# A change to a kernel

A Trainium2 kernel in raw Bass. Each change is traced through the code before it is run; then its result is given, and at the end why.

## The inputs

From the reference program:

~~~python
D_MODEL = 2048
BATCH = 1
SEQ = 512
DEPTH = 1
DEC_BATCH = 8
DEC_SEQ = 1
PAST_LEN = 2048
PAGE_SIZE = 128
N_HEADS = 16
N_KV_HEADS = 2
HEAD_DIM = 64
GROUP = N_HEADS // N_KV_HEADS
ATTN_WIDTH = N_HEADS * HEAD_DIM
KV_WIDTH = N_KV_HEADS * HEAD_DIM
WINDOW = 128
BLOCK = WINDOW
ROPE_THETA = 10000.0
CONV_WIDTH = D_MODEL // 2
CONV_K = 3
D_FF = 5632
PLE_DIM = 256
RMS_EPS = 1e-6
IN_COLS = ATTN_WIDTH + 2 * KV_WIDTH + 3 * CONV_WIDTH + 2 * D_MODEL
kernel_name = "hybrid_swa_sink_shortconv_convffn_step"
_drawn_inputs = setup_inputs
def setup_inputs(seed: int = 0) -> dict:
    key = jax.random.key(seed)
    ks = jax.random.split(key, 26)
    f32 = jnp.float32
    def nrm(k, shape, scale=1.0):
        return jax.random.normal(k, shape, f32) * scale
    def gain(k):
        return 1.0 + 0.05 * jax.random.normal(k, (DEPTH, D_MODEL), f32)
    return {
        "x_prompt": nrm(ks[0], (BATCH, SEQ, D_MODEL)),
        "x_sample": nrm(ks[1], (DEC_BATCH, DEC_SEQ, D_MODEL)),
        "state_attn_k": nrm(ks[2], (DEPTH, DEC_BATCH, WINDOW, N_KV_HEADS, HEAD_DIM)),
        "state_attn_v": nrm(ks[3], (DEPTH, DEC_BATCH, WINDOW, N_KV_HEADS, HEAD_DIM)),
        "state_conv": nrm(ks[4], (DEPTH, DEC_BATCH, CONV_K - 1, CONV_WIDTH)),
        "state_ffn_conv": nrm(ks[5], (DEPTH, DEC_BATCH, CONV_K - 1, D_FF)),
        "p_prompt": nrm(ks[6], (DEPTH, BATCH, SEQ, PLE_DIM)),
        "p_sample": nrm(ks[7], (DEPTH, DEC_BATCH, DEC_SEQ, PLE_DIM)),
        "norm_mix_pre": gain(ks[8]),
        "norm_mix_post": gain(ks[9]),
        "norm_ffn_pre": gain(ks[10]),
        "norm_ffn_post": gain(ks[11]),
        "w_in": nrm(ks[12], (DEPTH, D_MODEL, IN_COLS), D_MODEL ** -0.5),
        "attn_sinks": nrm(ks[13], (DEPTH, N_HEADS), 0.5),
        "conv_w": nrm(ks[14], (DEPTH, CONV_K, CONV_WIDTH), CONV_K ** -0.5),
        "w_attn_branch": nrm(ks[15], (DEPTH, ATTN_WIDTH, D_MODEL), ATTN_WIDTH ** -0.5),
        "w_conv_branch": nrm(ks[16], (DEPTH, CONV_WIDTH, D_MODEL), CONV_WIDTH ** -0.5),
        "b_gate": nrm(ks[17], (DEPTH, 2, D_MODEL), 0.02),
        "w_o": nrm(ks[18], (DEPTH, D_MODEL, D_MODEL), D_MODEL ** -0.5),
        "w_ffn_up": nrm(ks[19], (DEPTH, D_MODEL, 2 * D_FF), D_MODEL ** -0.5),
        "ffn_conv_w": nrm(ks[20], (DEPTH, CONV_K, D_FF), CONV_K ** -0.5),
        "ffn_conv_b": nrm(ks[21], (DEPTH, D_FF), 0.02),
        "w_ffn_down": nrm(ks[22], (DEPTH, D_FF, D_MODEL), D_FF ** -0.5),
        "w_ple": nrm(ks[23], (DEPTH, PLE_DIM, D_MODEL), PLE_DIM ** -0.5),
        "w_ple_gate": nrm(ks[24], (DEPTH, D_MODEL, D_MODEL), D_MODEL ** -0.5),
    }
def setup_inputs(seed=0):
    import zlib
    import numpy as np
    out = dict(_drawn_inputs(seed))
    spreads = {}
    factors = {'attn_sinks': 8.0, 'b_gate': 8.0, 'ffn_conv_b': 5.062}
    for name, (base, spread) in spreads.items():
        noise = np.random.default_rng([zlib.crc32(name.encode()), seed]).standard_normal(out[name].shape)
        drawn = base * np.exp(spread * noise) if base else spread * noise
        out[name] = __import__('jax').numpy.asarray(drawn.astype(out[name].dtype))
    for name, factor in factors.items():
        out[name] = (out[name] * factor).astype(out[name].dtype)
    return out
~~~

## The kernel

This version passes the check below. Parts that the changes do not touch are left out, as marked.

~~~python
from contextlib import ExitStack
import concourse.bass as bass
from concourse import mybir
import numpy as np
P = 128
D = 2048
KD = D // P
TP, TS = 512, 8
T = TP + TS
HALF = T // 2
HD, NH, NKV, GRP = 64, 16, 2, 8
KA = NH * HD // P
# ... lines 13 to 59 left out
NCHAN = C_FCONVB + KF
def build(nc, sstream, x_in, p_in, chan_in, sinkp_in, sinks_in, cstate_in, fstate_in,
# ... lines 62 to 65 left out
    with ExitStack() as ctx:
# ... lines 67 to 74 left out
        XB = T * 4
# ... lines 76 to 177 left out
        chan = sub("chan", [P, NCHAN])
        ones = sub("ones", [P, P])
        rstd = sub("rstd", [P, T])
        sq_acc = at("sq_acc", [P, 2, HALF], o[0] - XB)
# ... lines 182 to 197 left out
        pair = [ctx.enter_context(nc.psum_tensor(f"pair{i}", [P, 2, 512], f32)) for i in range(4)]
        bank = [pair[2][:, 0, :], pair[2][:, 1, :], pair[3][:, 0, :], pair[3][:, 1, :]]
        def both(i):
            return pair[i][:, :, 0:HALF]
# ... lines 202 to 221 left out
        SPLIT = split_of(range(U_O))
# ... lines 223 to 225 left out
        PLE_S = len(SPLIT)
# ... lines 227 to 274 left out
        def sem(name):
            return ctx.enter_context(nc.semaphore(name))
# ... lines 277 to 389 left out
        def _(sp):
            def load(r, parts=(2, 0, 1, 3)):
                nk = DOWN_NK[2] if r_of(U_DOWN + 16) <= r < r_of(U_GATE) else KH
                for q in parts:
# ... lines 394 to 397 left out
                    elif r - 2 == R_PLE:
                        sp.wait_ge(v_lo_rdy, PLE_S + 2 * q + 2)
# ... lines 400 to 415 left out
            sp.dma_start(chan[:, :], chan_in).then_inc(chan_ready, 16)
# ... lines 417 to 608 left out
        def _(pe):
# ... lines 610 to 613 left out
            def square_sum():
                pe.wait_ge(sq_added, KD - 1)
                pe.wait_ge(pool_set, 3)
                for h in range(2):
                    mm = pe.matmul(pair[1][:, h, 0:HALF], ones[:, :],
                                   sqacc1[:, h * HALF:(h + 1) * HALF], start=True, stop=True)
                mm.then_inc(sum_ready, 1)
            for k in range(KD):
# ... lines 622 to 624 left out
                for n, w in enumerate(quarter_of(k)[:2]):
                    if k % KH == 0:
                        pe.wait_ge(s_rdy[0][2 * n + k // KH], 16)
                    for h in range(2):
                        mm = pe.matmul(pair[2 + n][:, h, 0:HALF], w[:, quarter_of(k)[2]], x_half(k, h),
                                       start=k == 0, stop=k == KD - 1, skip_group_check=True)
                mm.then_inc(kv_used, 1)
            def rotate(r):
# ... lines 633 to 642 left out
                for h in range(2):
                    mm = pe.matmul(pair[2][:, h, 0:HALF], rotm[:, :],
# ... lines 645 to 732 left out
            def bank_of(j, parity):
                a, b = banks[(parity, 3, parity, 2, parity, 3, parity)[j]]
                return pair[a][:, b, 0:HALF]
# ... lines 736 to 753 left out
            def plain_unit(s):
# ... lines 755 to 759 left out
                for k in range(nk * 2):
                    pe.wait_ge((h_rdy, None, h2_rdy, None, None, None, xn_rdy)[s],
                               (KD if s == S_GATE else 0) + k + 1)
                    for n, outs in enumerate((((0, 1), (1, 1)), ((0, 0), (1, 0)))):
# ... lines 764 to 766 left out
                        for h in range(2):
# ... lines 768 to 770 left out
                            mm = pe.matmul(pair[a][:, b, 0:HALF],
# ... lines 772 to 832 left out
                            k = h * kh + kk
                            for n, (wt, r) in enumerate(((v_hi, hi), (v_hi, lo), (v_lo, hi))):
                                mm = pe.matmul(out, wt[:, slot, kk * P:kk * P + P], r[:, k, :],
                                               start=j in (0, 1, 3) and k == 0 and n == 0,
                                               stop=k == nk - 1 and n == 2,
                                               skip_group_check=True)
                        mm.then_inc(v_used, 1)
                    if j in also:
                        also[j]()
            def units(s):
                u0, n, _ = SETS[s]
                first_unit(s)
                unit(s, u0 + 1, 1)
                with pe.Fori(0, n // 2 - 1) as c:
                    unit(s, 2 * c + (u0 + 2), 0)
                    unit(s, 2 * c + (u0 + 3), 1)
            def half_sum(count):
                pe.wait_ge(sq_h_added, count)
                for h in range(2):
                    mm = pe.matmul(pair[2][:, h, 0:HALF], ones[:, :], sq_acc[:, h, :],
                                   start=True, stop=True)
                mm.then_inc(sum_ready, 1)
            def ple_tile(t):
                acc = (3, 1, 0)[t % 3]
                if t == 0:
                    pe.wait_ge(p_split, KP)
                if t == 1:
                    pe.wait_ge(c11_out, U_UP)
                    pe.wait_ge(c12_out, U_UP)
                if t == 2:
                    pe.wait_ge(c21_out, U_UP)
                if t >= 3:
                    pe.wait_ge(ple_free, t - 2)
                i = t // 2
                if t % 2 == 0:
                    pe.wait_ge(v_lo_rdy, PLE_S + i + 1)
                for kk in range(KP):
                    w = slice((2 * (t % 2) + kk) * P, (2 * (t % 2) + kk + 1) * P)
                    for n, (wt, r) in enumerate(((v_hi, p_hi), (v_hi, p_lo), (v_lo, p_hi))):
                        for h in range(2):
                            mm = pe.matmul(pair[acc][:, h, 0:HALF], wt[:, (PLE_S + i) % 4, w],
                                           r[:, kk, h * HALF:(h + 1) * HALF],
                                           start=kk == 0 and n == 0, stop=kk == KP - 1 and n == 2)
                mm.then_inc(v_used if t % 2 else ple_done, 1)
            first_unit(0)
            for u in range(1, U_O):
                unit(0, u, u % 2, between(u))
            def branch_step(m, p, n):
                if isinstance(m, int) and m == 0:
                    pe.wait_ge(m_ready, 16)
                elif isinstance(m, int) and m == 1:
                    pe.wait_ge(a_rdy, 16)
                else:
                    pe.wait_ge(br_free, m - 1)
                if n:
                    pe.wait_ge(br_rdy, 2 * KA)
                for h in range(2):
                    pe.wait_ge(v_lo_rdy, 2 * m + (BR_S + h + 1))
                    slot = (BR_S + 2 * p + h) % 4
                    for kk in range(4):
                        k = 4 * h + kk
                        if isinstance(m, int) and m == 0:
                            pe.wait_ge(br_rdy, k + 1)
                        for i, (wt, r) in enumerate(((v_hi, br_hi[n]), (v_hi, br_lo[n]),
                                                     (v_lo, br_hi[n]))):
                            for half in range(2):
                                mm = pe.matmul(pair[2 + p][:, half, 0:HALF],
                                               wt[:, slot, kk * P:kk * P + P],
                                               r[:, k, half * HALF:(half + 1) * HALF],
                                               start=k == 0 and i == 0, stop=k == KA - 1 and i == 2)
                    mm.then_inc(v_used, 1)
            branch_step(0, 0, 0)
            branch_step(1, 1, 0)
            with pe.Fori(1, KA) as i:
                for p in range(2):
                    branch_step(2 * i + p, p, 0)
            with pe.Fori(KA, KD) as i:
                for p in range(2):
                    branch_step(2 * i + p, p, 1)
            units(1)
# ... lines 913 to 919 stand in the diff
                pe.wait_ge(xsq_ready, n + 1)
                for h in range(2):
                    mm = pe.matmul(pair[2][:, h, 0:HALF], ones[:, :],
# ... lines 923 to 936 stand in the diff
            def warm(func, n):
                nc.scalar.activation(table_out[:, n:n + 1], chan[:, 0:1], func)
            def root(n):
                act.wait_ge(inv_ready, n + 1)
                src = nv_a if n == 0 else nv_s
                nc.scalar.activation(rstd[:, :], src[:, :], ACT.Sqrt).then_inc(rstd_ready, 1)
            act.wait_ge(chan_ready, 16)
            for k in range(KD):
                act.wait_ge(x_part[[a <= k < b for a, b in X_PARTS].index(True)], 32)
                if k >= 2:
                    act.wait_ge(sq_added, max(k - 2, 1))
                nc.scalar.activation(two(sq_a[k % 2][:, :]), x_tile(k), ACT.Square)\
                  .then_inc(sq_ready, 1)
                nc.scalar.activation(x_tile(k), x_tile(k), ACT.Copy,
                                     scale=chan[:, C_MIXPRE + k:C_MIXPRE + k + 1]).then_inc(x_rdy, 1)
            warm(ACT.Sqrt, 0)
            root(0)
            warm(ACT.Sigmoid, 1)
            def v_high(n):
                if n >= len(SPLIT):
                    return
                if n >= 4:
                    act.wait_ge(v_used, used_by(n - 4) + 1)
                u, j, h = SPLIT[n]
                r, q, src = split_src(n)
                if q is None:
                    act.wait_ge({1: s1_done, 2: s2_done, 4: s3_done, 5: s4_done}[j], 2 * (u - earlier(u)) + h + 1)
                else:
                    act.wait_ge(s_rdy[r % 2][q], 16 * (r // 2 + 1))
                width = src.shape[1]
                nc.scalar.activation(v_hi[:, n % 4, 0:width], src, ACT.Copy).then_inc(v_hi_rdy, 1)
            def o_high(s, j):
                u0 = SETS[s][0]
                if s == 1 and j <= 4:
                    act.wait_ge(v_used, BR_H + (NBR if j < 4 else 2 * NBR))
                elif s == 2 and j == 0:
                    act.wait_ge(v_used, PLE_H + NPH)
                elif s:
                    act.wait_ge(v_used, h_of(u0 - 1, j, 1) + 1)
                if s == 2 and 1 <= j <= 4:
                    act.wait_ge(ple_stored[j - 1], 16)
                if s == 2 and j == 5:
                    act.wait_ge(sum_ready, 3)
                if s == S_GATE and j == 6:
                    act.wait_ge(y_stored[0], 32)
                for h in range(2):
                    if j in (1, 2, 4, 6):
                        act.wait_ge({1: t1_done, 2: t2_done, 4: t3_done, 6: t4_done}[j], 2 * s + h + 1)
                    elif 3 <= s <= 5:
                        act.wait_ge(f_in[{0: 0, 3: 2, 5: 3}[j]], 16 * (s - 2))
                    else:
                        act.wait_ge((h_rdy, merged_ready, h2_rdy, None, None, None, xn_rdy)[s],
                                    (KD if s == S_GATE else 0) + (4 * h + 4 if j == 0 else KH + 4 * h + 4))
                    nc.scalar.activation(o_hi[j][:, halves(s, h), :], raw_of(s, j)[:, halves(s, h), :],
                                         ACT.Copy).then_inc(o_hi_rdy, 1)
            def copied(u, j, dst, done):
                act.wait_ge(v_used, h_of(u, j, 1) + 1)
                a, b = ((0, u % 2), (1, 1), (0, u % 2))[j]
                nc.scalar.activation(dst, pair[a][:, b, 0:HALF], ACT.Copy).then_inc(done, 1)
            def first_unit(s, evac):
                u = SETS[s][0]
                nxt = s_of(u + 1, 0)
                o_high(s, 0)
                evac(u, 0)
                evac(u, 3)
                o_high(s, 1)
                evac(u, 5)
                o_high(s, 2)
                o_high(s, 3)
                o_high(s, 4)
                v_high(nxt)
                v_high(nxt + 1)
                o_high(s, 5)
                evac(u, 9)
                evac(u, 11)
                v_high(nxt + 2)
                v_high(nxt + 3)
            def plain_unit(s, d11, d12, d22, d21):
                u = SETS[s][0]
                nxt = s_of(u + 1, 0)
                for j in range(5):
                    o_high(s, j)
                v_high(nxt)
                v_high(nxt + 1)
                o_high(s, 5)
                act.wait_ge(v_used, h_of(u, 6, 1) + 1)
                for dst, (a, b), done in ((d11, (0, 1), c11_out), (d12, (1, 1), c12_out),
                                          (d22, (1, 0), c22_out), (d21, (0, 0), c21_out)):
                    if dst is not None:
                        nc.scalar.activation(dst, pair[a][:, b, 0:HALF], ACT.Copy).then_inc(done, 1)
                v_high(nxt + 2)
                v_high(nxt + 3)
            def unit(u, evac, ahead=14):
                n = s_of(u, 0)
                for i in range(14):
                    if (u, i // 2, i % 2) in place and s_of(u, i // 2, i % 2) + 4 < n + ahead:
                        v_high(s_of(u, i // 2, i % 2) + 4)
# ... lines 1034 to 1084 left out
            def sigmoid_g(u, n):
# ... lines 1086 to 1088 left out
                nc.scalar.activation(d_h[u % 2][:, n, :], d_h[u % 2][:, n, :], ACT.Sigmoid,
                                     bias=chan[:, C_BGATE + KD * n + i:C_BGATE + KD * n + i + 1])\
# ... lines 1091 to 1114 left out
            def conv_first(m):
                for n in range(2):
# ... lines 1117 to 1120 left out
                    nc.scalar.activation(cv[n][:, 0:TP], d_h[(U_CONV + 3 * m + 1) % 2][:, n, 0:TP],
                                         ACT.Copy, scale=chan[:, c:c + 1]).then_inc(cv_tap, 1)
# ... lines 1123 to 1133 left out
                  .then_inc(ss_exp, 1)
            def h_evac(u, i):
                d, k = d_h[u % 2], kind(u)
                if u and kind(u - 1) == "g" and i in (0, 1):
                    sigmoid_g(u - 1, i)
                if i == (0 if is_first(u) else 1):
                    if stores_before(u):
                        act.wait_ge(h_stored[u % 2], 16 * stores_before(u))
                    if k == "B":
                        act.wait_ge(z_rdy, 2 * ((u - U_CONV) // 3) + 2)
                    if U_CONV + 3 <= u <= U_SIG + 1 and kind(u - 2) == "u":
                        act.wait_ge(cv_rdy, 2 * ((u - 2 - U_CONV) // 3) + 1)
                    copied(u, 0, d[:, 0, 0:HALF], r1_out)
                if i == 3:
                    if U_CONV + 3 <= u <= U_SIG + 1 and kind(u - 2) == "u":
                        act.wait_ge(cv_rdy, 2 * ((u - 2 - U_CONV) // 3) + 2)
                    copied(u, 1, d[:, 1, HALF:T], r5_out)
                if i == 5:
                    copied(u, 2, d[:, 0, HALF:T], r2_out)
                if k == "B" and i == 2:
                    conv_first((u - U_CONV) // 3)
                if u == U_CONV + 3 and i == 4:
                    sample_scaled()
                if u == U_CONV + 3 and i == 7:
                    sample_exp()
                if u in TURN and i == 1:
                    turned(TURN[u])
                if u in TURN and i == 7:
                    attention_out(TURN[u])
                if u in ATT and i == 3:
                    exponentials(ATT[u])
                if u == LAST and i == 10:
                    turned(ATT[u])
                if u == LAST and i == 12:
                    attention_out(ATT[u])
            d = d_h[0]
            plain_unit(0, d[:, 0, 0:HALF], d[:, 0, HALF:T], d[:, 1, HALF:T], d[:, 1, 0:HALF])
            by(0, h_evac)
            def br_high(n, k):
                act.wait_ge(br_in[k // 2], 16 * n + 16)
                if n:
                    act.wait_ge(v_used, h_of(U_O - 1, 6, 1) + 1)
                nc.scalar.activation(br_hi[n][:, k, :], br_raw[n][:, k, :], ACT.Copy)\
                  .then_inc(br_hi_rdy, 1)
            for k in range(KA):
                if k == 0:
                    act.wait_ge(v_used, h_of(U_O - 1, 3, 1) + 1)
                br_high(0, k)
            v_high(BR_S + 2)
            v_high(BR_S + 3)
            sigmoid_g(U_O - 1, 0)
            sigmoid_g(U_O - 1, 1)
            warm(ACT.Sqrt, 2)
            for m in range(NBR):
                if m + 2 < NBR:
                    v_high(BR_S + 2 * m + 4)
                    v_high(BR_S + 2 * m + 5)
                if 4 <= m < 4 + KA:
                    br_high(1, m - 4)
            by(1, wo_evac)
            y_square(U_UP - 1, 2)
            y_square(U_UP - 1, 3)
            def ple_evac(t):
                if t % 2 == 0:
                    act.wait_ge(ple_done, t // 2 + 1)
                else:
                    act.wait_ge(v_used, PLE_H + t // 2 + 1)
                if t < 4:
                    act.wait_ge(v_used, h_of(U_UP - 1, 6, 1) + 1)
                nc.scalar.activation(two(ple_sb[:, t, :]), both((3, 1, 0)[t % 3]), ACT.Copy)\
                  .then_inc(ple_free, 1)
            def square_x(n):
                act.wait_ge(xn_rdy, n + 1)
                if n >= 4:
                    act.wait_ge(xsq_summed, n - 3)
                if n == 0:
                    act.wait_ge(v_used, h_of(U_UP - 1, 5, 1) + 1)
                nc.scalar.activation(sq_x[n % 4][:, :], y_sb[:, n, :], ACT.Square)\
                  .then_inc(xsq_ready, 1)
            for t in range(6):
# ... lines 1214 to 1227 stand in the diff
            ple_evac(14)
            ple_evac(15)
            warm(ACT.Gelu_apprx_tanh, 3)
            def gelu(t):
                act.wait_ge(fconv_ready, t + 1)
                if t:
                    act.wait_ge(f_ready, t)
                nc.scalar.activation(ge[:, :], fcv[:, :], ACT.Gelu_apprx_tanh,
                                     bias=chan[:, C_FCONVB + t:C_FCONVB + t + 1])\
                  .then_inc(gelu_ready, 1)
            def tap(t):
                u = U_UP + t
                act.wait_ge(c11_out, u + 1)
                act.wait_ge(c12_out, u + 1)
                nc.scalar.activation(fcv[:, 0:TP], fzb[t % 2][:, 0:TP], ACT.Copy,
                                     scale=chan[:, C_FCONVW + t:C_FCONVW + t + 1]).then_inc(conv_tap, 1)
            def up_evac(u, i):
                t = u - U_UP
                z = fzb[u % 2]
                if i == 0 and t:
                    tap(t - 1)
                if i == (0 if is_first(u) else 1):
                    if t >= 2:
                        act.wait_ge(fconv_ready, t - 1)
                    copied(u, 0, z[:, 2:2 + HALF], r1_out)
                if i == 3:
                    if t >= 2:
                        act.wait_ge(f_ready, t - 1)
                    copied(u, 1, g_half[u % 2][:, :], r5_out)
                if i == 4 and t:
                    gelu(t - 1)
                if i == 5:
                    copied(u, 2, z[:, 2 + HALF:2 + T], r2_out)
            act.wait_ge(x_stored[2], 16)
            act.wait_ge(x_stored[3], 16)
            act.wait_ge(h2_rdy, KD)
            plain_unit(2, fzb[0][:, 2:2 + HALF], fzb[0][:, 2 + HALF:2 + T], g_half[0][:, :], None)
            by(2, up_evac)
            def first_down(u, i):
                if u == U_DOWN and i == 0:
                    tap(KF - 1)
                if u == U_DOWN and i == 5:
                    gelu(KF - 1)
                y_evac(False, True)(u, i)
            by(3, first_down)
            warm(ACT.Sqrt, 4)
            by(4, y_evac(False, False))
            by(5, y_evac(True, False))
            y_square(U_GATE - 1, 2)
            y_square(U_GATE - 1, 3)
            root(3)
            warm(ACT.Sigmoid, 5)
            def d_of(u):
                return d_first if u == U_GATE else d_sb[u % 2]
            def sigmoid(u, n):
                act.wait_ge(c11_out if n == 0 else c22_out, u + 1)
                act.wait_ge(c12_out if n == 0 else c21_out, u + 1)
                d = d_of(u)
                nc.scalar.activation(d[:, n, :], d[:, n, :], ACT.Sigmoid).then_inc(sig_ready, 1)
            def gate_evac(u, i):
                g = u - U_GATE
                d = d_of(u)
                if i == 0 and g:
                    sigmoid(u - 1, 0)
                if i == 1 and g:
                    sigmoid(u - 1, 1)
                if i == (0 if is_first(u) else 1):
                    if g == 1:
                        act.wait_ge(x2_stored[0], 16)
                        act.wait_ge(o_rdy, 14 * S_GATE + 2)
                        act.wait_ge(t3_done, 2 * S_GATE + 2)
                    if g == 2:
                        act.wait_ge(x_out, 2)
                    if g >= 3:
                        act.wait_ge(y_stored[g % 2], 32 * (g // 2))
                    copied(u, 0, d[:, 0, 0:HALF], r1_out)
                if i == 3:
                    copied(u, 1, d[:, 1, HALF:T], r5_out)
                if i == 5:
                    copied(u, 2, d[:, 0, HALF:T], r2_out)
# ... lines 1308 to 1314 left out
        def _(dve):
# ... lines 1316 to 1344 left out
            def states():
                dve.wait_ge(tab_ready, 16 * 8)
                for nb, wcol, state, dst in ((KA, C_CONVW, cst_sb, cs_s), (KF, C_FCONVW, fst_sb, fs_s)):
                    if nb == KF:
                        dve.wait_ge(state_done, 1)
                    for j, o_ in ((0, dst), (1, cst_tmp)):
                        st.done(dve.tensor_tensor(
                            o_[:, 0:nb, :], state[:, :, :, j],
                            chan[:, wcol + nb * j:wcol + nb * (j + 1)].unsqueeze(2)
# ... lines 1354 to 1470 left out
            def conv_w(tap, j):
                return chan[:, C_CONVW + KA * tap + j:C_CONVW + KA * tap + j + 1]
# ... lines 1473 to 1599 left out
            def x_bank(u):
                return pair[0][:, u % 2, 0:HALF]
            y_bank, z_bank = pair[1][:, 0, 0:HALF], pair[1][:, 1, 0:HALF]
# ... lines 1603 to 1693 left out
            def add_square(u, m):
# ... lines 1695 to 1698 left out
                dve.tensor_tensor(sq_acc[:, half, :], sq_acc[:, half, :], sq_h[:, n % 2, :], ALU.add)\
# ... lines 1700 to 1850 left out
            def new_x(gain, turn, after={}):
                def product(k):
                    dve.scalar_tensor_tensor(out=y_sb[:, k, :], in0=y_sb[:, k, :],
                                             scalar=chan[:, gain + k:gain + k + 1], in1=rstd[:, :],
# ... lines 1855 to 1868 left out
            v_low(PLE_S + 4)
            invert(1)
            v_low(PLE_S + 5)
            dve.wait_ge(rstd_ready, 2)
            new_x(C_MIXPOST, 0, {3: lambda: v_low(PLE_S + 6), 10: lambda: v_low(PLE_S + 7)})
            invert(2)
            dve.wait_ge(rstd_ready, 3)
            def h2(k):
                dve.wait_ge(xn_rdy, k + 1)
                dve.scalar_tensor_tensor(out=x_tile(k), in0=two(y_sb[:, k, :]),
                                         scalar=chan[:, C_FFNPRE + k:C_FFNPRE + k + 1],
# ... lines 1880 to 1884 left out
            def conv(t, step):
                z = fzb[t % 2]
                def w(n):
                    c = C_FCONVW + n * KF + t
                    return chan[:, c:c + 1]
# ... lines 1890 to 1976 left out
        def _(pool):
            pool.memset(kT_sb[:, 0:BLK], 0.0).then_inc(pool_set, 1)
            pool.memset(v_tok[:, 0, :], 0.0).then_inc(pool_set, 1)
            pool.memset(ones[:, :], 1.0).then_inc(pool_set, 1)
            pool.wait_ge(h_rdy, KD)
            pool.wait_ge(kv_out, 2)
            pool.memset(sq_acc[:, :, :], 0.0).then_inc(sq_h_added, 1)
# ... lines 1984 to 2023 left out
            pool.memset(sq_acc[:, :, :], 0.0).then_inc(sq_h_added, 1)
def kernel(**inputs):
# ... lines 2026 to 2070 left out
    chan = np.concatenate([cols(v["norm_mix_pre"]), cols(v["norm_mix_post"]),
# ... lines 2072 to 2098 left out
    feeds = dict(
        sstream=sstream, x=x, p=p, chan=chan, sinkp=sinkp, sinks=sinks,
# ... lines 2101 to 2134 left out
~~~

## The check

Each version is built for the chip and then run in the instruction-level simulator with its race detector on. The run must end, and the outputs must be finite and agree with the reference within bounds. A version can fail by a data race, a semaphore race, a deadlock, NaN or inf, wrong values, a read of memory that it has not written, or a refusal by the build. The simulator fills memory that was never written with NaN and refuses most reads of bytes that still belong to an earlier tile.

## Change 1, to the kernel above

~~~diff
--- before.py
+++ after.py
@@ -913,7 +913,7 @@
             for t in range(2):
                 ple_tile(t)
             half_sum(1 + 4 * N_O)
-            for t in range(2, 6):
+            for t in range(2, 9):
                 ple_tile(t)
             pe.wait_ge(inv_ready, 2)
             for n in range(KD):
@@ -923,14 +923,17 @@
                                    sq_x[n % 4][:, h * HALF:(h + 1) * HALF],
                                    start=n == 0, stop=n == KD - 1)
                 mm.then_inc(xsq_summed if n < KD - 1 else sum_ready, 1)
-                if n % 2 and n < 12:
-                    ple_tile(6 + n // 2)
+                if n in (4, 8, 12):
+                    ple_tile(8 + n // 4)
             for t in range(12, KD):
                 ple_tile(t)
             pe.wait_ge(ple_free, KD)
             for s in range(2, S_GATE + 1):
                 if s == S_GATE:
                     half_sum(2 + 4 * N_O + 4 * 8)
+                    for n in range(14):
+                        pe.matmul(pair[3][:, n % 2, 0:HALF], ones[:, :], chan[:, 0:HALF],
+                                  start=True, stop=True)
                 units(s)
         @block.scalar
         def _(act):
@@ -1214,14 +1217,15 @@
                 ple_evac(t)
                 if t % 2 and t < 4:
                     v_high(PLE_S + 4 + t // 2)
+            v_high(PLE_S + 6)
             root(1)
-            v_high(PLE_S + 6)
+            for t in range(6, 9):
+                ple_evac(t)
+            v_high(PLE_S + 7)
             for n in range(KD):
                 square_x(n)
-                if n >= 3 and n % 2 and n < 14:
-                    ple_evac(6 + (n - 3) // 2)
-                if n == 7:
-                    v_high(PLE_S + 7)
+                if n in (5, 9, 13):
+                    ple_evac(9 + (n - 5) // 4)
             ple_evac(12)
             ple_evac(13)
             root(2)
~~~

### Trace

1. The diff, hunk by hunk.
 - PE: tiles 2..8 now issue before `pe.wait_ge(inv_ready, 2)` (was 2..5). PSUM pairs 3, 1, 0; `v_hi`/`v_lo` slots; `ple_free`, `v_used`, `ple_done`.
 - PE square-sum loop: tiles 9, 10, 11 now follow n = 4, 8, 12 (6..11 followed n = 1, 3, .., 11).
 - PE before the gate set: 14 new matmuls, `ones` by `chan[:, 0:HALF]`, into pair 3, banks 0/1, no semaphore.
 - ACT: `v_high(PLE_S + 6)` moves ahead of `root(1)`; evacs 6..8 and `v_high(PLE_S + 7)` follow `root(1)`; evacs 9, 10, 11 follow `square_x` 5, 9, 13.

2. Are all tiles issued and evacuated once? PE: 0, 1, then 2..8, then 8 + 4//4 = 9, 10, 11, then 12..15. ACT: 0..5, 6..8, then 9 + 0, 9 + 1, 9 + 2, then 12..15. Both ascend without gaps. So `ple_free`, `ple_done` and the odd-tile `v_used` increments keep their order, and `ple_done >= t // 2 + 1` still means tile t.

3. Does tile 6, 7 or 8 overwrite an unevacuated accumulator? `acc = (3, 1, 0)[t % 3]` gives 6 to pair 3 (last tile 3), 7 to pair 1 (tile 4), 8 to pair 0 (tile 5). `pe.wait_ge(ple_free, t - 2)` asks for 4, 5, 6: evacs 3, 4, 5. ACT does those in the range(6) loop, before anything that depends on the root. Closed for data and for progress.

4. Weights for tiles 6..8. Tile 6 has i = 3 and waits `v_lo_rdy >= PLE_S + 4`, the count through entry PLE_S+3. Tile 8 has i = 4 and waits PLE_S + 5, needing `v_low(PLE_S + 4)`. DVE issues that before `invert(1)`. Its high half comes from `v_high(PLE_S + 4)` after evac 1, which waits for the consumer of entry PLE_S, tile 1. Tile 8 therefore needs nothing behind `inv_ready`. PE reaches `inv_ready >= 2` having already issued `half_sum`, so `invert(1)` has its sum. No cycle.

5. ACT's moved `v_high(PLE_S + 6)`: could it block `root(1)` for ever? It waits `used_by(n - 4) + 1`, the release of entry PLE_S+2, used by tiles 4 and 5; tile 5's last matmul increments `v_used`. Tile 5 needs `ple_free >= 3`, and evacs 0..2 are earlier on ACT. Its source is one of the four quarters of the PLE round, and the SP line `v_lo_rdy, PLE_S + 2 * q + 2` pairs two entries per quarter, so refilling quarter 3 waits for PLE_S + 8. The staged bytes survive until split. Satisfiable.

6. After `root(1)`: evac 6 waits `ple_done >= 4`, evac 7 `v_used >= PLE_H + 4`, evac 8 `ple_done >= 5`. PE issues all three tiles before its square sums, so these are met without `square_x`. `v_high(PLE_S + 7)` waits for entry PLE_S+3, finished by tile 7. DVE wants `v_low(PLE_S + 6)` after product 3 and `v_low(PLE_S + 7)` after product 10; both highs precede `square_x(0)` on ACT, and neither depends on a product. Good.

7. The interleaved loop by hand. n = 0: PE waits `xsq_ready >= 1`, ACT gives it from `square_x(0)`. n = 4: `square_x(4)` waits `xsq_summed >= 1`; PE sums it and issues tile 9, which needs `ple_free >= 7` (evac 6, done). ACT runs `square_x(5)` (`xsq_summed >= 2`), then evac 9, waiting for the already reachable tile 9.
 Tile 10 after n = 8: `ple_free >= 8` (evac 7), `v_lo_rdy >= PLE_S + 6`, given by `v_low(PLE_S + 5)` right after `invert(1)`. Evac 10 follows `square_x(9)`, which needs `xsq_summed >= 6`. Tile 11 after n = 12: `ple_free >= 9`; evac 11 follows `square_x(13)`, which needs 10. Each evac waits for a tile placed after a sum whose square ACT has already issued.

8. The tail. Tile 12 needs `ple_free >= 10` and `v_lo_rdy >= PLE_S + 7`; tile 14 needs 12 and PLE_S + 8; tile 15 needs 13. Evacs 9..13 precede `root(2)`, and the n = 15 sum increments `sum_ready` before tile 12. Evacs 14 and 15 after `root(2)` have no reverse dependence. No deadlock.

9. Does the sum in pair 2 collide with the extra tiles? Tiles only touch pairs 0, 1, 3. The first write of pair 2 by the square sum still stands behind `inv_ready >= 2`, after DVE's read of `half_sum`. Closed.

10. Are the early evacs safe in SBUF? `ple_sb[:, 6..8, :]` is written earlier relative to DVE's products. The unit-end wait `h_of(U_UP - 1, 6, 1) + 1` was taken at t < 4 on the same engine, and `root(1)` adds the `inv_ready` order. The guards `ple_stored[j - 1]` in `o_high` tie these bytes to the operand buffers, not to `y_sb`. The allocation itself is left out, so an overlap with something the products read cannot be excluded; no printed line suggests one.

11. New matmuls, the operands. HALF = 260. The printed columns count two mix gains and one ffn gain visibly (48), gate bias 32, conv weights 24, FFN conv 132, bias 44: 280 without the post-FFN gain, 296 with it. The slice fits either way, and one DMA writes all of `chan`. ACT waits `chan_ready` before its `x_rdy` increments, which PE consumes early, so PE is ordered after that DMA. `ones` is covered by `pool_set >= 3`. Output 260 fp32 is 1040 bytes, inside one 2 KiB bank.

12. Is pair 3 idle then? Its last tile is 15 (15 % 3 = 0), and PE waits `ple_free >= KD` = 16 before the sets. Sets 2..6 evacuate pairs 0 and 1: `x_bank` is pair 0, `y_bank`/`z_bank` pair 1, and `plain_unit` names pairs 0 and 1. `half_sum` uses pair 2, which DVE may be reading during the new matmuls, but that is a different bank. Nobody reads pair 3 afterwards. Rewriting one bank seven times is on PE alone; the Trainium skill's TensorE page states that MATMULs start and complete in program order, and each group opens and stops itself. The finite product is discarded, and no semaphore count shifts.

13. Weighing: the tile and evac reorder keeps every count, and each wait traces to an earlier issue. The riskiest new access is the write to pair 3 before the gate set, closed by `pe.wait_ge(ple_free, KD)` and the absence of later readers. The residual doubt is the unprinted layout of `ple_sb`. The forecast is a pass.

Verdict before the run: it passes the check (chance of passing: 88 in 100).

### Result

The version passed the check. It also gave the right result on a Trainium2 chip.

## Why change 1 passed

A near version read memory that it had not written, or went out of bounds:

~~~text
RuntimeError: Attempt to read data for sbuf tensor sq_acc_154 (id: 111) accessed memory that's potentially conflicting with
  - rstd_153 (line 74, 
~~~

From that version to this one:

~~~diff
--- before.py
+++ after.py
@@ -932,8 +932,7 @@
                 if s == S_GATE:
                     half_sum(2 + 4 * N_O + 4 * 8)
-                    for n in range(7):
-                        for h in range(2):
-                            pe.matmul(pair[3][:, h, 0:HALF], ones[:, :], sq_acc[:, h, :],
-                                      start=True, stop=True)
+                    for n in range(14):
+                        pe.matmul(pair[3][:, n % 2, 0:HALF], ones[:, :], chan[:, 0:HALF],
+                                  start=True, stop=True)
                 units(s)
         @block.scalar
~~~

The three reordered pieces keep their counts: `pe.wait_ge(ple_free, t - 2)` guards each accumulator for tiles 6 to 11, and PE's tiles and ACT's evacuations both still ascend.

The place that could most easily break is the filler after `half_sum`, which needs an operand whose bytes stay put. The near version streamed `sq_acc[:, h, :]`. The message names that read against `rstd`. `sq_acc` is placed by `at("sq_acc", [P, 2, HALF], o[0] - XB)`: 2 × 260 × 4 = 2080 bytes, as large as `rstd`, declared just before it. The message shows that they share memory; `o` is left out.

`half_sum` ends with `mm.then_inc(sum_ready, 1)`. That increment releases `sq_acc`: the inversion follows, then `root(3)` writes `rstd` after `act.wait_ge(inv_ready, n + 1)`. Filler matmuls queued behind that increment can read after the write. That `root(3)` is the writer is likely; the printed message stops short of it.

`chan[:, 0:HALF]` removes this read. No printed line writes `chan` after its one load, and `half_sum`'s own reads of `sq_acc` stay before the release. Output goes to pair 3, free after `pe.wait_ge(ple_free, KD)`.

The deciding rule, that the simulator refuses most reads of bytes that another tensor has written since, comes from the message and the check's description. The changed version also ran correctly on the chip; no chip run of the near one is printed.

The trace in hindsight. The forecast was right. Steps 3 to 8 decided the reorder: the recounted waits agree, such as `ple_free` 4, 5, 6 for tiles 6, 7, 8 and `xsq_summed` 1, 2, 6, 10 for squares 4, 5, 9, 13. Steps 11 and 12 closed the filler's load and output bank. Step 11 checked that `chan` is written before the read, but not that its bytes stay untouched until the last filler, which is what the near version got wrong for its operand. Step 10 rested on the left-out placement of `ple_sb`, step 5 on the left-out `split_src`, and step 11 on PE's left-out `x_rdy` wait; the pass shows no fault there in the simulated run.

To carry over. When filler matmuls are added behind an instruction whose increment releases its operand, check that the filler's own operand shares no bytes with a tensor that a later engine step, let through by that increment, will write.
